# Order of the early constant and rank-weight loads, and the place of the PE waits around the gate-rank and gate projections in layer 0

A Trainium2 kernel in raw Bass, reviewed for correctness before it was run.

## The reference

~~~python
import math
import jax
import jax.numpy as jnp
from jax import lax
import numpy as np
D_MODEL = 1024
BATCH = 1
SEQ = 256
DEPTH = 2
MEM_LEN = 256
ROPE_THETA = 500000.0
ROPE_FRAC = 4
LN_EPS = 1e-5
NEG_INF = -1e30
DEEPNORM_ALPHA = (2 * DEPTH) ** 0.25
DEEPNORM_BETA = (8 * DEPTH) ** -0.25
A_HEADS = 4
A_QK_DIM = D_MODEL // 32
A_V_DIM = 2 * A_QK_DIM
A_QBLK = 128
B_HEADS = 6
B_HEAD_DIM = D_MODEL // 16
B_GROUPS = ((128, 1), (512, 4), (2048, 16))
C_HEADS = 4
C_K_DIM = 3 * D_MODEL // 64
C_V_DIM = 3 * D_MODEL // 32
C_GATE_RANK = 16
C_GATE_TAU = 16.0
C_CHUNK = 16
IN_SPLITS = (
    A_HEADS * 2 * A_QK_DIM, A_HEADS * 2 * A_QK_DIM, A_HEADS * A_V_DIM,
    B_HEADS * B_HEAD_DIM, B_HEADS * B_HEAD_DIM, B_HEADS * B_HEAD_DIM,
    C_HEADS * C_K_DIM, C_HEADS * C_K_DIM, C_HEADS * C_V_DIM, C_HEADS * C_V_DIM,
    C_GATE_RANK,
)
IN_BOUNDS = tuple(int(c) for c in np.cumsum((0,) + IN_SPLITS))
IN_COLS = IN_BOUNDS[-1]
VALUE_SLOTS = (2, 5, 8)
XA_HEADS = 4
XA_HEAD_DIM = D_MODEL // XA_HEADS
F_DENSE = ((8 * D_MODEL // 3 + 127) // 128) * 128
N_EXPERTS = 8
TOP_K = 2
F_MOE = 7 * D_MODEL // 2
N_DENSE = (DEPTH + 1) // 2
N_MOE = DEPTH // 2
kernel_name = 'hybrid_diff_dilated_gla_deepnorm_moe'
def layer_norm(x, g, b):
    xf = x.astype(jnp.float32)
    mu = xf.mean(-1, keepdims=True)
    var = jnp.square(xf - mu).mean(-1, keepdims=True)
    return ((xf - mu) * lax.rsqrt(var + LN_EPS) * g + b).astype(x.dtype)
def rms_norm(x, g):
    xf = x.astype(jnp.float32)
    return (xf * lax.rsqrt(jnp.mean(xf * xf, -1, keepdims=True) + LN_EPS) * g).astype(x.dtype)
def apply_partial_rope(x, positions):
    rot = x.shape[-1] // ROPE_FRAC
    inv_freq = ROPE_THETA ** (-jnp.arange(0, rot, 2, dtype=jnp.float32) / rot)
    ang = positions.astype(jnp.float32)[..., None] * inv_freq
    bshape = ang.shape[:2] + (1,) * (x.ndim - 3) + ang.shape[-1:]
    cos = jnp.cos(ang).reshape(bshape).astype(x.dtype)
    sin = jnp.sin(ang).reshape(bshape).astype(x.dtype)
    x1, x2, xp = x[..., :rot // 2], x[..., rot // 2:rot], x[..., rot:]
    return jnp.concatenate([x1 * cos - x2 * sin, x2 * cos + x1 * sin, xp], axis=-1)
def diff_attention(q, k, v, lam, lam_init, norm_g):
    bsz, seq, heads, _, dqk = q.shape
    nqb = seq // A_QBLK
    scale = dqk ** -0.5
    q_blocks = q.reshape(bsz, nqb, A_QBLK, heads, 2, dqk).transpose(1, 0, 2, 3, 4, 5)
    starts = jnp.arange(nqb, dtype=jnp.int32) * A_QBLK
    kpos = jnp.arange(seq, dtype=jnp.int32)
    def one_block(args):
        qb, start = args
        s = jnp.einsum('bqhmd,bkhmd->bhmqk', qb, k, preferred_element_type=jnp.float32) * scale
        qpos = start + jnp.arange(A_QBLK, dtype=jnp.int32)
        causal = kpos[None, :] <= qpos[:, None]
        p = jax.nn.softmax(jnp.where(causal, s, NEG_INF), axis=-1)
        a = p[:, :, 0] - lam * p[:, :, 1]
        return jnp.einsum('bhqk,bkhd->bqhd', a.astype(v.dtype), v)
    o = lax.map(one_block, (q_blocks, starts))
    o = o.transpose(1, 0, 2, 3, 4).reshape(bsz, seq, heads, v.shape[-1])
    return rms_norm(o, norm_g) * (1.0 - lam_init)
def dilated_group(q, k, v, window, dilation):
    bsz, seq, heads, dh = q.shape
    span = window // dilation
    sub_len = seq // dilation
    nb = -(-sub_len // span)
    pad = nb * span - sub_len
    def to_blocks(t):
        t = t.reshape(bsz, sub_len, dilation, heads, dh).transpose(0, 2, 3, 1, 4)
        t = jnp.pad(t, ((0, 0), (0, 0), (0, 0), (0, pad), (0, 0)))
        return t.reshape(bsz, dilation, heads, nb, span, dh)
    def with_prev(t):
        prev = jnp.pad(t, ((0, 0), (0, 0), (0, 0), (1, 0), (0, 0), (0, 0)))[:, :, :, :-1]
        return jnp.concatenate([prev, t], axis=4)
    qb = to_blocks(q)
    kk = with_prev(to_blocks(k))
    vv = with_prev(to_blocks(v))
    s = jnp.einsum('brhnqd,brhnkd->brhnqk', qb, kk, preferred_element_type=jnp.float32) * dh ** -0.5
    qi = jnp.arange(span)[:, None]
    ki = jnp.arange(2 * span)[None, :]
    dist = qi + span - ki
    band = (dist >= 0) & (dist <= span)
    has_prev = (jnp.arange(nb) > 0)[:, None, None] | (ki >= span)[None]
    valid = band[None] & has_prev
    s = jnp.where(valid, s, NEG_INF)
    m = s.max(-1, keepdims=True)
    p = jnp.exp(s - m)
    l = p.sum(-1, keepdims=True)
    o = jnp.einsum('brhnqk,brhnkd->brhnqd', (p / l).astype(v.dtype), vv)
    lse = (m + jnp.log(l))[..., 0]
    def from_blocks(t):
        t = t.reshape((bsz, dilation, heads, nb * span) + t.shape[5:])[:, :, :, :sub_len]
        t = jnp.moveaxis(t, 3, 1)
        return t.reshape((bsz, seq, heads) + t.shape[4:])
    return from_blocks(o), from_blocks(lse)
def dilated_attention(q, k, v):
    outs, lses = zip(*[dilated_group(q, k, v, w, r) for (w, r) in B_GROUPS])
    wts = jax.nn.softmax(jnp.stack(lses, axis=0), axis=0)
    return jnp.einsum('gbsh,gbshd->bshd', wts.astype(q.dtype), jnp.stack(outs, axis=0))
def gla_chunked(q, k, v, log_a):
    bsz, seq, heads, dk = q.shape
    dv = v.shape[-1]
    n = seq // C_CHUNK
    def to_chunks(t):
        return t.astype(jnp.float32).reshape(bsz, n, C_CHUNK, heads, t.shape[-1]).transpose(0, 3, 1, 2, 4)
    q, k, v, log_a = map(to_chunks, (q, k, v, log_a))
    q = q * dk ** -0.5
    b = jnp.cumsum(log_a, axis=3)
    causal = jnp.tril(jnp.ones((C_CHUNK, C_CHUNK), dtype=bool))
    diff = b[:, :, :, :, None, :] - b[:, :, :, None, :, :]
    decay = jnp.exp(jnp.where(causal[:, :, None], diff, NEG_INF))
    scores = jnp.einsum('bhnid,bhnjd,bhnijd->bhnij', q, k, decay)
    o_intra = jnp.einsum('bhnij,bhnjv->bhniv', scores, v)
    b_last = b[:, :, :, -1]
    u = jnp.einsum('bhncd,bhncv->bhndv', k * jnp.exp(b_last[:, :, :, None] - b), v)
    def step(state, inp):
        g, u_n = inp
        return jnp.exp(g)[..., None] * state + u_n, state
    init = jnp.zeros((bsz, heads, dk, dv), jnp.float32)
    _, s_prev = lax.scan(step, init, (jnp.moveaxis(b_last, 2, 0), jnp.moveaxis(u, 2, 0)))
    s_prev = jnp.moveaxis(s_prev, 0, 2)
    o_inter = jnp.einsum('bhncd,bhndv->bhncv', q * jnp.exp(b), s_prev)
    return (o_intra + o_inter).transpose(0, 2, 3, 1, 4).reshape(bsz, seq, heads, dv)
def hybrid_mixer(x, positions, w_in, lam_q1, lam_k1, lam_q2, lam_k2, lam_init,
                 diff_g, gla_wa2, gla_ba, gla_g, w_out):
    bsz, seq, _ = x.shape
    h = x @ w_in
    qa, ka, va, qb, kb, vb, qc, kc, vc, gc, rc = jnp.split(h, IN_BOUNDS[1:-1], axis=-1)
    qa = apply_partial_rope(qa.reshape(bsz, seq, A_HEADS, 2, A_QK_DIM), positions)
    ka = apply_partial_rope(ka.reshape(bsz, seq, A_HEADS, 2, A_QK_DIM), positions)
    va = va.reshape(bsz, seq, A_HEADS, A_V_DIM)
    f32 = jnp.float32
    lam = (jnp.exp(jnp.sum(lam_q1.astype(f32) * lam_k1.astype(f32)))
           - jnp.exp(jnp.sum(lam_q2.astype(f32) * lam_k2.astype(f32))) + lam_init)
    oa = diff_attention(qa, ka, va, lam, lam_init, diff_g)
    qb = apply_partial_rope(qb.reshape(bsz, seq, B_HEADS, B_HEAD_DIM), positions)
    kb = apply_partial_rope(kb.reshape(bsz, seq, B_HEADS, B_HEAD_DIM), positions)
    vb = vb.reshape(bsz, seq, B_HEADS, B_HEAD_DIM)
    ob = dilated_attention(qb, kb, vb)
    log_a = jax.nn.log_sigmoid((rc @ gla_wa2 + gla_ba).astype(f32)) / C_GATE_TAU
    oc = gla_chunked(qc.reshape(bsz, seq, C_HEADS, C_K_DIM), kc.reshape(bsz, seq, C_HEADS, C_K_DIM),
                     vc.reshape(bsz, seq, C_HEADS, C_V_DIM), log_a.reshape(bsz, seq, C_HEADS, C_K_DIM))
    oc = rms_norm(oc, gla_g).astype(x.dtype) * jax.nn.silu(gc.reshape(bsz, seq, C_HEADS, C_V_DIM))
    o = jnp.concatenate([oa.reshape(bsz, seq, -1), ob.reshape(bsz, seq, -1),
                         oc.reshape(bsz, seq, -1)], axis=-1)
    return o @ w_out
def memory_cross_attention(x, mem, wq, wkv, wo):
    bsz, seq, _ = x.shape
    q = (x @ wq).reshape(bsz, seq, XA_HEADS, XA_HEAD_DIM)
    k, v = jnp.split(mem @ wkv, 2, axis=-1)
    k = k.reshape(bsz, mem.shape[1], XA_HEADS, XA_HEAD_DIM)
    v = v.reshape(bsz, mem.shape[1], XA_HEADS, XA_HEAD_DIM)
    s = jnp.einsum('bqhd,bkhd->bhqk', q, k, preferred_element_type=jnp.float32) * XA_HEAD_DIM ** -0.5
    p = jax.nn.softmax(s, axis=-1)
    o = jnp.einsum('bhqk,bkhd->bqhd', p.astype(v.dtype), v).reshape(bsz, seq, D_MODEL)
    return o @ wo
def swiglu(x, w13, w2):
    gate, up = jnp.split(x @ w13, 2, axis=-1)
    return (jax.nn.silu(gate) * up) @ w2
def moe_swiglu(x, router, w13, w2):
    logits = (x @ router).astype(jnp.float32)
    top_vals, top_idx = lax.top_k(logits, TOP_K)
    top_w = jax.nn.softmax(top_vals, axis=-1)
    gates = jnp.einsum('bsk,bske->bse', top_w, jax.nn.one_hot(top_idx, N_EXPERTS, dtype=jnp.float32))
    out = jnp.zeros_like(x)
    for e in range(N_EXPERTS):
        out = out + gates[..., e:e + 1].astype(x.dtype) * swiglu(x, w13[e], w2[e])
    return out
def setup_inputs(seed: int = 0) -> dict:
    key = jax.random.key(seed)
    ks = jax.random.split(key, 28)
    def nrm(k, shape, scale):
        return jax.random.normal(k, shape, jnp.float32) * scale
    def gain(k, shape):
        return 1.0 + 0.02 * jax.random.normal(k, shape, jnp.float32)
    def bias(k, shape):
        return 0.02 * jax.random.normal(k, shape, jnp.float32)
    col_scale = np.ones((IN_COLS,), np.float32)
    for slot in VALUE_SLOTS:
        col_scale[IN_BOUNDS[slot]:IN_BOUNDS[slot + 1]] = DEEPNORM_BETA
    offset = jax.random.randint(ks[2], (BATCH, 1), 0, 4096, dtype=jnp.int32)
    positions = (offset + jnp.arange(SEQ, dtype=jnp.int32)[None, :]).astype(jnp.int32)
    ds = D_MODEL ** -0.5
    return {
        'x': nrm(ks[0], (BATCH, SEQ, D_MODEL), 1.0),
        'mem': nrm(ks[1], (BATCH, MEM_LEN, D_MODEL), 1.0),
        'positions': positions,
        'w_in': nrm(ks[3], (DEPTH, D_MODEL, IN_COLS), ds) * jnp.asarray(col_scale),
        'lam_q1': nrm(ks[4], (DEPTH, A_QK_DIM), 0.1),
        'lam_k1': nrm(ks[5], (DEPTH, A_QK_DIM), 0.1),
        'lam_q2': nrm(ks[6], (DEPTH, A_QK_DIM), 0.1),
        'lam_k2': nrm(ks[7], (DEPTH, A_QK_DIM), 0.1),
        'diff_norm_g': gain(ks[8], (DEPTH, A_V_DIM)),
        'gla_wa2': nrm(ks[9], (DEPTH, C_GATE_RANK, C_HEADS * C_K_DIM), C_GATE_RANK ** -0.5),
        'gla_ba': nrm(ks[10], (DEPTH, C_HEADS * C_K_DIM), 0.1),
        'gla_norm_g': gain(ks[11], (DEPTH, C_V_DIM)),
        'w_out': nrm(ks[12], (DEPTH, D_MODEL, D_MODEL), ds * DEEPNORM_BETA),
        'ln_mix_g': gain(ks[13], (DEPTH, D_MODEL)),
        'ln_mix_b': bias(ks[14], (DEPTH, D_MODEL)),
        'xa_wq': nrm(ks[15], (DEPTH, D_MODEL, D_MODEL), ds),
        'xa_wkv': jnp.concatenate([nrm(ks[16], (DEPTH, D_MODEL, D_MODEL), ds),
                                   nrm(ks[17], (DEPTH, D_MODEL, D_MODEL), ds * DEEPNORM_BETA)], axis=-1),
        'xa_wo': nrm(ks[18], (DEPTH, D_MODEL, D_MODEL), ds * DEEPNORM_BETA),
        'ln_xa_g': gain(ks[19], (DEPTH, D_MODEL)),
        'ln_xa_b': bias(ks[20], (DEPTH, D_MODEL)),
        'ffd_w13': nrm(ks[21], (N_DENSE, D_MODEL, 2 * F_DENSE), ds * DEEPNORM_BETA),
        'ffd_w2': nrm(ks[22], (N_DENSE, F_DENSE, D_MODEL), F_DENSE ** -0.5 * DEEPNORM_BETA),
        'moe_router': nrm(ks[23], (N_MOE, D_MODEL, N_EXPERTS), ds),
        'moe_w13': nrm(ks[24], (N_MOE, N_EXPERTS, D_MODEL, 2 * F_MOE), ds * DEEPNORM_BETA),
        'moe_w2': nrm(ks[25], (N_MOE, N_EXPERTS, F_MOE, D_MODEL), F_MOE ** -0.5 * DEEPNORM_BETA),
        'ln_ffn_g': gain(ks[26], (DEPTH, D_MODEL)),
        'ln_ffn_b': bias(ks[27], (DEPTH, D_MODEL)),
    }
def reference(x, mem, positions, w_in, lam_q1, lam_k1, lam_q2, lam_k2, diff_norm_g, gla_wa2, gla_ba,
              gla_norm_g, w_out, ln_mix_g, ln_mix_b, xa_wq, xa_wkv, xa_wo, ln_xa_g, ln_xa_b,
              ffd_w13, ffd_w2, moe_router, moe_w13, moe_w2, ln_ffn_g, ln_ffn_b):
    for l in range(DEPTH):
        lam_init = 0.8 - 0.6 * math.exp(-0.3 * l)
        mix = hybrid_mixer(x, positions, w_in[l], lam_q1[l], lam_k1[l], lam_q2[l], lam_k2[l], lam_init,
                           diff_norm_g[l], gla_wa2[l], gla_ba[l], gla_norm_g[l], w_out[l])
        x = layer_norm(DEEPNORM_ALPHA * x + mix, ln_mix_g[l], ln_mix_b[l])
        xa = memory_cross_attention(x, mem, xa_wq[l], xa_wkv[l], xa_wo[l])
        x = layer_norm(DEEPNORM_ALPHA * x + xa, ln_xa_g[l], ln_xa_b[l])
        if l % 2 == 0:
            f = swiglu(x, ffd_w13[l // 2], ffd_w2[l // 2])
        else:
            f = moe_swiglu(x, moe_router[l // 2], moe_w13[l // 2], moe_w2[l // 2])
        x = layer_norm(DEEPNORM_ALPHA * x + f, ln_ffn_g[l], ln_ffn_b[l])
    return x
_drawn_inputs = setup_inputs
def setup_inputs(seed=0):
    import zlib
    import numpy as np
    out = dict(_drawn_inputs(seed))
    spreads = {}
    factors = {'lam_q1': 5.85,
     'lam_k1': 2.85,
     'lam_q2': 8.0,
     'lam_k2': 4.877,
     'diff_norm_g': 23.648,
     'gla_wa2': 2.9,
     'gla_ba': 7.247,
     'gla_norm_g': 21.625}
    for name, (base, spread) in spreads.items():
        noise = np.random.default_rng([zlib.crc32(name.encode()), seed]).standard_normal(out[name].shape)
        drawn = base * np.exp(spread * noise) if base else spread * noise
        out[name] = jnp.asarray(drawn.astype(out[name].dtype))
    for name, factor in factors.items():
        out[name] = (out[name] * factor).astype(out[name].dtype)
    return out
~~~

## The kernel before

This version passed the check below.

Parts that the change does not touch are left out, as marked.

~~~python
import math
from contextlib import ExitStack
import numpy as np
import concourse.bass as bass
from concourse import mybir
F32 = mybir.dt.float32
I32 = mybir.dt.int32
F32R = mybir.dt.float32r
ALU = mybir.AluOpType
ACT = mybir.ActivationFunctionType
AX = mybir.AxisListType.X
P = 128
D = 1024
S = 256
T = S // P
KC = D // P
N = 512
DEPTH = 2
ALPHA = (2 * DEPTH) ** 0.25
EPS = 1e-5
NEG = -1e30
THETA = 500000.0
AH, AQ, AV = 4, 32, 64
BH, BD = 6, 64
CH, CK, CV, CR = 4, 48, 96, 16
TAU = 16.0
XH, XD = 4, 256
A_Q, A_K, A_VAL = 0, 256, 512
B_Q, B_K, B_VAL = 768, 1152, 1536
C_Q, C_K, C_VAL, C_G, C_RANK = 1920, 2112, 2304, 2688, 3072
IN_COLS = 3088
F_DENSE = 2816
NE, F_MOE = 8, 3584
EXTRA = 3
ROPE = 8
RAW_SLOTS = 7
DENSE_SLOTS = 5
SPLIT_SLOTS = 3
RAW_ORDER = (6, 4, 0, 1, 2, 5, 3)
HALF = KC * N // 2
IN_P, KV_P, OUT_P, Q_P, O_P = 6, 4, 2, 2, 2
MIX_PANELS = IN_P + KV_P + OUT_P + Q_P + O_P
FFN_CHUNKS = -(-F_DENSE // N)
# ... lines 44 to 46 left out
DENSE_HALVES = [(l, n, g) for l in range(DEPTH) for n in range(L1 if l == 0 else MIX_PANELS)
                for g in range(1 if n == L1 - 1 else 2)]
SPLIT_HALVES = [(l, n, g) for l, n, g in DENSE_HALVES if not IN_P <= n < IN_P + KV_P]
HALF_AT = {name: i for i, name in enumerate(DENSE_HALVES)}
SPLIT_AT = {name: i for i, name in enumerate(SPLIT_HALVES)}
HIGH_SLOTS = 5
LAST_SLOTS = 4
# ... lines 54 to 73 left out
HIGH_HOME = high_homes()
HIGH_BEFORE = {name: max((m for m in SPLIT_HALVES[:i] if HIGH_HOME[m] == HIGH_HOME[name]), default=None)
               for i, name in enumerate(SPLIT_HALVES)}
MOE_PAIRS = F_MOE // N
ITEM_HALVES = 6 * MOE_PAIRS
UNITS = 7
TURNED_AT = [4 * n + 11 for n in range(MOE_PAIRS - 1)] + [35]
GATHERED_AT = [37, 40]
SCATTERED_AT = [4, 5, 10, 11]
ADDED_AT = [7, 8, 13, 14]
EXTRAS_AT = [8, 11, 15, 19, 23]
LEVELS = 7
GSTEPS = LEVELS + 2
MAGIC = 1.5 * 2.0 ** 23
# ... lines 88 to 113 left out
def bass_decoder(nc, a, out):
    ctx = ExitStack()
    with ctx:
        def sb(name, shape, dt=F32):
            return ctx.enter_context(nc.sbuf_tensor(name, shape, dt))
        def sem(name):
            return ctx.enter_context(nc.semaphore(name))
        with ExitStack() as scope:
            ring_r = scope.enter_context(nc.sbuf_tensor("ring_r", [P, RAW_SLOTS, HALF], F32R))
# ... lines 123 to 154 left out
        with ExitStack() as scope:
            def sbe(name, shape, dt=F32):
                return scope.enter_context(nc.sbuf_tensor(name, shape, dt))
# ... lines 158 to 172 left out
        with ExitStack() as scope:
            def twin(name, shape):
                return scope.enter_context(nc.sbuf_tensor(name, shape, F32R))
# ... lines 176 to 223 left out
        wa2 = sb("wa2", [CR, DEPTH, CH * CK])
        w_rank = sb("w_rank", [P, DEPTH, KC, CR])
        pos_i = sb("pos_i", [P, T], I32)
        pos = sb("pos", [P, T])
# ... lines 228 to 242 left out
        ps = ctx.enter_context(nc.psum_tensor("ps", [P, 8, N], F32))
        x_in, mem_in = sem("x_in"), sem("mem_in")
        x_rest, rank_in = sem("x_rest"), sem("rank_in")
        first_in, first_hi = sem("first_in"), sem("first_hi")
        warm_set = sem("warm_set")
        pos_in, const_in = sem("pos_in"), sem("const_in")
        ln_in = sem("ln_in")
        dense_in = [sem(f"dense_in{s}") for s in range(DENSE_SLOTS)]
# ... lines 251 to 314 left out
        CONSTS = 13
        POWERS = 3 + 3 * T
        KV_ACT, KV_DVE = 6, 2
        TURN = {"x0": 0, "mem": 1}
        for l in range(DEPTH):
            for n, name in enumerate(("mix", "x1", "q", "xa", "x2", "x3")):
                TURN[name, l] = 2 + 6 * l + n
        def acc_use(l, n):
            return l * L1_ACC + (n if n < IN_P else n - KV_P)
        def w_panel(l, n):
            def cols(w, c0, width=N):
                return w.rearrange("(c p) n -> p c n", p=P)[:, :, c0:c0 + width]
            for w, count in ((a["w_in"][l], IN_P), (a["xa_wkv"][l], KV_P), (a["w_out"][l], OUT_P),
                             (a["xa_wq"][l], Q_P), (a["xa_wo"][l], O_P)):
                if n < count:
                    return cols(w, n * N)
                n -= count
            if n < 2 * FFN_CHUNKS:
                width = min(N, F_DENSE - n // 2 * N)
                return cols(a["ffd_w13"][0], (n % 2) * F_DENSE + n // 2 * N, width)
            n -= 2 * FFN_CHUNKS
            r0, r1 = 4 * n, min(4 * n + 4, F_DENSE // P)
            return a["ffd_w2"][0].rearrange("(c p) n -> p c n", p=P)[:, r0:r1, :]
        def dense_src(l, n, g):
            src = w_panel(l, n)
            c = 2 if n >= L1 - W2_P else 4
            return src[:, c * g:c * (g + 1), :]
        def dense_view(buffer, l, n, g):
            _, c, w = dense_src(l, n, g).shape
            return buffer[:, 0:c * w].rearrange("p (c n) -> p c n", c=c)
        def raw_half(l, n, g):
            return dense_view(ring[:, HALF_AT[l, n, g] % DENSE_SLOTS, :], l, n, g)
        def high_half(l, n, g):
            home = HIGH_HOME[l, n, g]
            return high_split[home] if home in high_split else dense_view(high[home], l, n, g)
        def as_high(view, l, n, g):
            return view.rearrange("p (s t) n -> p s t n", s=2) if HIGH_HOME[l, n, g] in high_split else view
        def high_chunk(l, n, g, c):
            view = high_half(l, n, g)
            return view[:, c // 2, c % 2, :] if HIGH_HOME[l, n, g] in high_split else view[:, c, :]
        def low_half(l, n, g):
            return dense_view(ring_r[:, HALF_AT[l, n, g] % DENSE_SLOTS, :], l, n, g)
        def half_view(buffer, q, slots):
            return buffer[:, q % slots, :].rearrange("p (c n) -> p c n", c=4 if q < 4 * MOE_PAIRS else 2)
        def piece_bank(i):
            return (1, 1, 5, 7, 5, 2, 3, 1)[i]
        def piece_out(i):
            n, t = divmod(i, 2)
            if n < 2:
                return kT[:, 2 * i:2 * i + 2, :].rearrange("p c s -> p (c s)")
            return v_mem[:, t, (n - 2) * N:(n - 1) * N]
        def score_view(u, i):
            if u < 4:
                return ps[:, 4 + i, 0:P * (u % 2 + 1)]
            j, t = divmod(i, 2)
            return ps[:, 4 + 2 * j, P * t:P * (2 * t + 1)]
        def logit_bank(t):
            return 2 * (acc_use(DEPTH - 1, MIX_PANELS - O_P) % 2) + 1 if t else 4
        def wait_used(engine, index):
            l, n, g = DENSE_HALVES[index]
            if n == L1 - 1:
                engine.wait_ge(w2_ready, T)
            elif g == 0 or n >= L1 - W2_P:
                own = sum(1 for m, k, c in DENSE_HALVES[:index + 1] if (c == 0 or k >= L1 - W2_P) and k != L1 - 1)
                engine.wait_ge(dense_used, own)
            elif IN_P <= n < IN_P + KV_P:
                engine.wait_ge(kv_psum, 2 * KV_P * l + 2 * (n - IN_P) + 2)
            else:
                u = acc_use(l, n)
                engine.wait_ge(acc_ready[2 * (u % 2) + 1], u // 2 + 1)
        def level_bank(s):
            return 5 if s % 2 else 7
        def cross_bank(t, i):
            return ps[:, 4 + 2 * t + i // 2, i % 2 * S:(i % 2 + 1) * S]
        block = ctx.enter_context(nc.Block())
        @block.sync
        def _(sp):
            def load_x(t, signal):
                sp.dma_start(x[:, t, :], a["x"][0].rearrange("(t p) d -> p t d", p=P)[:, t, :]).then_inc(signal, 16)
            load_x(0, x_in)
            sp.dma_start(ident, a["square"][:, 0, :]).then_inc(x_in, 16)
            sp.dma_start(raw_half(*SPLIT_HALVES[0])[:, 0:2, :], dense_src(*SPLIT_HALVES[0])[:, 0:2, :])\
                .then_inc(first_in, 16)
            sp.dma_start(raw_half(*SPLIT_HALVES[0])[:, 2:4, :], dense_src(*SPLIT_HALVES[0])[:, 2:4, :])\
                .then_inc(dense_in[0], 16)
            load_x(1, x_rest)
            def load_constants():
                for dst, src in (
                    (square[:, 1:4, :], a["square"][:, 1:4, :]),
                    (mask_a[:, :, :], a["mask_a"]), (mask_b[:, :, :], a["mask_b"]), (level[:, :, :], a["level"]),
                    (lamv[:, :, 0, :], a["lam_q1"].unsqueeze(0).to_broadcast([P, DEPTH, AQ])),
                    (lamv[:, :, 1, :], a["lam_k1"].unsqueeze(0).to_broadcast([P, DEPTH, AQ])),
                    (lamv[:, :, 2, :], a["lam_q2"].unsqueeze(0).to_broadcast([P, DEPTH, AQ])),
                    (lamv[:, :, 3, :], a["lam_k2"].unsqueeze(0).to_broadcast([P, DEPTH, AQ])),
                    (g_a[:, :, :], a["diff_norm_g"].unsqueeze(0).to_broadcast([P, DEPTH, AV])),
                    (g_c[:, :, :], a["gla_norm_g"].unsqueeze(0).to_broadcast([P, DEPTH, CV])),
                    (ba[:, :, :], a["gla_ba"].unsqueeze(0).to_broadcast([P, DEPTH, CH * CK])),
                    (wa2[:, :, :], a["gla_wa2"].rearrange("l r n -> r l n")),
                    (w_router[:, :, :], a["moe_router"][0].rearrange("(c p) e -> p c e", p=P)),
                ):
                    sp.dma_start(dst, src).then_inc(const_in, 16)
            def load_ln(k):
                l, s = divmod(k, 3)
                g, b = (("ln_mix_g", "ln_mix_b"), ("ln_xa_g", "ln_xa_b"), ("ln_ffn_g", "ln_ffn_b"))[s]
                if k:
                    sp.wait_ge(ln_done, T * k)
                for n, w in enumerate((g, b)):
                    sp.dma_start(ln_gb[:, n, :], a[w][l:l + 1, :].to_broadcast([P, D])).then_inc(ln_in, 16)
            def dense(l, n):
                for g in range(1 if n == L1 - 1 else 2):
                    at = HALF_AT[l, n, g]
                    if at == 0:
                        continue
                    if at >= DENSE_SLOTS:
                        wait_used(sp, at - DENSE_SLOTS)
                    sp.dma_start(raw_half(l, n, g), dense_src(l, n, g)).then_inc(dense_in[at % DENSE_SLOTS], 16)
            for l in range(DEPTH):
                for n in range(L1 if l == 0 else MIX_PANELS):
                    dense(l, n)
                    if l == 0 and n == 1:
                        sp.dma_start(mem_tok, a["mem"][0].rearrange("(t p) d -> p t d", p=P)).then_inc(mem_in, 16)
                    if l == 0 and n == 2:
                        load_constants()
                    if l == 0 and n in (2, 4):
                        m = n // 2 - 1
                        sp.dma_start(w_rank[:, m, :, :], a["w_in"][m].rearrange("(c p) n -> p c n", p=P)[:, :, C_RANK:])\
                            .then_inc(rank_in, 16)
                    if n == IN_P + KV_P + OUT_P - 1:
                        load_ln(3 * l)
                    if n == MIX_PANELS - 1:
                        load_ln(3 * l + 1)
                    if l == 0 and n == MIX_PANELS - 1:
                        for m, w in enumerate(("ln_xa_g", "ln_xa_b")):
                            sp.dma_start(ln_cols[:, m, :], a[w][DEPTH - 1].rearrange("(c p) -> p c", p=P),
                                         allow_slow_non_contiguous=True).then_inc(cols_in, 16)
                    if n == L1 - 1:
                        load_ln(3 * l + 2)
            def item_half(q, i, e):
                if q < 4 * MOE_PAIRS:
                    c0 = (q // 2 % 2) * F_MOE + q // 4 * N
                    r = 4 * (q % 2)
                    src = a["moe_w13"][0, e].rearrange("(c p) n -> p c n", p=P)[:, r:r + 4, c0:c0 + N]
                else:
                    r = 2 * (q - 4 * MOE_PAIRS)
                    src = a["moe_w2"][0, e].rearrange("(c p) n -> p c n", p=P)[:, r:r + 2, :]
                slot = ring[:, RAW_ORDER[q % RAW_SLOTS], :].rearrange("p (c n) -> p c n", c=4 if q < 4 * MOE_PAIRS else 2)
                sp.dma_start(slot, src).then_inc(raw_in[q % RAW_SLOTS], 16)
            def item_halves(i, e, first=0):
                for q in range(first, ITEM_HALVES):
                    if first and q == first + 6:
                        load_ln(5)
                    sp.wait_ge(lo_ready, ITEM_HALVES * i + (q - RAW_SLOTS + 1))
                    item_half(q, i, e)
            for q, slot in enumerate(RAW_ORDER):
                if slot < DENSE_SLOTS:
                    wait_used(sp, max(i for i in range(len(DENSE_HALVES)) if i % DENSE_SLOTS == slot))
                elif slot == DENSE_SLOTS:
                    wait_used(sp, max(HALF_AT[name] for name in SPLIT_HALVES if HIGH_HOME[name] == "ring"))
                else:
                    sp.wait_ge(gla_out, T * DEPTH)
                item_half(q, 0, 0)
            item_halves(0, 0, RAW_SLOTS)
            with sp.Fori(1, NE) as i:
                item_halves(i, i)
            sp.wait_ge(table_ready, 1)
            n_items = sp.value_load(table_i[0:1, 0:1], min_val=NE, max_val=NE + EXTRA)
            with sp.If(n_items > NE):
                with sp.Fori(NE, n_items) as i:
                    e = sp.value_load(table_i[0:1, bass.ds(i - (NE - 1), 1)], min_val=0, max_val=NE - 1)
                    item_halves(i, e)
            for m, (t, at) in enumerate(((0, slice(0, D)), (1, slice(0, N)), (1, slice(N, D)))):
                sp.wait_ge(ln_done, T * 5 + m + 1)
                sp.dma_start(out[0].rearrange("(t p) d -> p t d", p=P)[:, t, at], acc[:, t, at]).then_inc(out_done, 16)
            sp.wait_ge(out_done, 16 * 3)
        @block.gpsimd
        def _(pool):
            pool.memset(above[:, 0, :, :, :], 1.0).then_inc(warm_set, 1)
            pool.memset(mhalf[:, :], -0.5).then_inc(pstep, 1)
            pool.memset(cpad[:, :, :, CK:64], 0.0).then_inc(pstep, 1)
            pool.wait_ge(pstep, 2)
            def clear(parity):
                pool.memset(qk[:, parity, :, :], 0.0).then_inc(zeros_ready, 1)
            def power(k, c):
                pool.wait_ge(var_ready, k + 1)
                pool.tensor_tensor(rstd[:, c], var[:, c], mhalf[:, c], ALU.pow).then_inc(rstd_ready, 1)
            for l in range(DEPTH):
                pool.wait_ge(scores_ready, UNITS * l + 1)
                clear(1)
                power(POWERS * l, slice(0, 8))
                pool.wait_ge(gate_silu, l + 1)
                for t in range(T):
                    gate = h[:, t, C_G:C_RANK].rearrange("p (h k) -> p h k", h=CH)
                    pool.tensor_tensor(gate, gate, g_c[:, l, :].unsqueeze(1).to_broadcast([P, CH, CV]), ALU.mult)\
                        .then_inc(gate_scaled, 1)
                pool.wait_ge(pv_done, UNITS * (l + 1))
                clear(0)
                for t in range(T):
                    power(POWERS * l + 1 + t, slice(4 * t, 4 * t + 4))
                for n in range(3 * T):
                    power(POWERS * l + 3 + n, slice(n % T, n % T + 1))
        @block.scalar
        def _(act):
            step = [0]
            def done(ins):
                step[0] += 1
                ins.then_inc(sstep, 1)
                act.wait_ge(sstep, step[0])
            def take(l, n, t, dst, signal):
                u = acc_use(l, n)
                b = 2 * (u % 2) + t
                act.wait_ge(acc_ready[b], u // 2 + 1)
                act.copy(dst, ps[:, b, :]).then_inc(signal, 1)
                act.wait_ge(signal, signal_count[signal.name] + 1)
                signal_count[signal.name] += 1
                act.sem_inc(acc_taken[b], 1)
            signal_count = {h_act.name: 0, q_act.name: 0}
            def turn(m, dst, tiles=range(T)):
                for t in tiles:
                    b = 2 * t
                    act.wait_ge(tp_ready[b], m + 1)
                    act.copy(dst[:, 0:4, t * P:(t + 1) * P],
                             ps[:, 4 + b, :].rearrange("p (c s) -> p c s", c=4)).then_inc(tp_taken[b], 1)
# ... lines 537 to 581 left out
            for l in range(DEPTH):
                for n in range(IN_P):
# ... lines 584 to 590 left out
                    if n == 1:
                        act.wait_ge(rank_in, 16 * (l + 1))
                        act.copy(wr_hi, w_rank[:, l, :, :]).then_inc(wr_high, 1)
                    if l == 0 and n == 1:
                        turn(TURN["mem"], memT)
                    if n == 2:
                        act.wait_ge(rankT_psum, l + 1)
# ... lines 598 to 632 left out
                for u in range(UNITS):
# ... lines 634 to 649 left out
                    if u == 5:
                        act.activation(dec, dec, ACT.Exp, scale=-1.0).then_inc(dec_exp, 1)
                act.activation(h[:, :, C_G:C_RANK], h[:, :, C_G:C_RANK], ACT.Silu).then_inc(gate_silu, 1)
                split_high(1)
                take_piece(l, 5)
# ... lines 655 to 795 left out
        def _(dve):
# ... lines 797 to 913 left out
            for l in range(DEPTH):
                lam_init = 0.8 - 0.6 * math.exp(-0.3 * l)
                for n in range(IN_P):
# ... lines 917 to 923 left out
                    if n == 1:
                        dve.wait_ge(wr_high, l + 1)
                        dve.tensor_tensor(wr_lo, w_rank[:, l, :, :], wr_hi.bitcast(F32), ALU.subtract).then_inc(wr_ready, 1)
                    if l == 0 and n == 1:
                        turn(TURN["mem"], memT)
                        dve.wait_ge(const_in, 16 * CONSTS)
                    if n == 1:
                        lv = lamv[:, l, :, :].rearrange("p (m two) k -> p m two k", two=2)
# ... lines 932 to 979 left out
                def masked_max(u):
                    U = UNITS * l + u
# ... lines 982 to 1102 left out
                for t in range(T):
# ... lines 1104 to 1108 left out
                    dve.wait_ge(gate_scaled, T * l + t + 1)
                    done(dve.tensor_tensor(oc, oc, h[:, t, C_G:C_RANK], ALU.mult))
                    dve.sem_inc(mixed, 1)
                turn_split(TURN["mix", l], (0,))
# ... lines 1113 to 1406 left out
        def _(pe):
            def turn_tile(m, src, t):
                for g in range(2):
# ... lines 1410 to 1415 left out
                    ins.then_inc(tp_ready[b], 1)
            def turned(m, t):
                for b in (2 * t, 2 * t + 1):
                    pe.wait_ge(tp_taken[b], m + 1)
            HI_LO = ((0, 0), (1, 0), (0, 1))
# ... lines 1421 to 1430 left out
            STEPS = 24
# ... lines 1432 to 1434 left out
                for t in tiles:
                    b = 2 * (u % 2) + t
                    if u >= 2 and steps[0] == 0:
                        pe.wait_ge(acc_taken[b], u // 2)
                    for step in steps:
                        g, m, c = step // 12, step // 4 % 3, step % 4
                        if t == 0 and c == 0:
                            part_ready(l, n, g, m)
                        p, q = HI_LO[m]
                        k = 4 * g + c
                        if p == 1 and MIX_PANELS - O_P <= n < MIX_PANELS:
                            lhs = xa_lo[t][:, k, :]
                        else:
                            lhs = (x_hi, x_lo)[p][:, k, t * P:(t + 1) * P]
                        weights = low_half(l, n, g)[:, c, :] if q else high_chunk(l, n, g, c)
                        ins = pe.matmul(ps[:, b, 0:w], lhs, weights, start=(step == 0), stop=(step == STEPS - 1))
                        if t == T - 1 and step == 11:
                            ins.then_inc(dense_used, 1)
                    if steps[-1] == STEPS - 1:
                        ins.then_inc(acc_ready[b], 1)
            def gemm_pair(l, n, t):
                gemm(l, n, (t,))
                gemm(l, n + 1, (t,))
            def piece(l, i, chunks=range(KC)):
                n, t = divmod(i, 2)
                if chunks[0] == 0:
                    if i == 0:
                        pe.wait_ge(acc_taken[1], acc_use(l, 4) // 2 + 1)
                    if i == 1:
                        pe.wait_ge(kv_act, KV_ACT * l + 1)
                    if i == 4:
                        pe.wait_ge(kv_act, KV_ACT * l + 2)
                    if i == 7:
                        pe.wait_ge(dilated_taken, l + 1)
                for step in chunks:
                    if n < 2:
                        block, c0 = divmod(step, 4)
                        parts = (2 * c0, 2 * c0 + 1)
                    else:
                        parts = (step,)
                    for k in parts:
                        g, c = divmod(k, 4)
                        if c == 0 and t == 0 and (n >= 2 or block == 0):
                            raw_ready(l, IN_P + n, g)
                        weights = raw_half(l, IN_P + n, g)[:, c, :]
                        if n < 2:
                            ins = pe.matmul(ps[:, piece_bank(i), block * S:(block + 1) * S],
                                            weights[:, (2 * t + block) * P:(2 * t + block + 1) * P], memT[:, k, :],
                                            start=(k == 0), stop=(k == KC - 1))
                        else:
                            ins = pe.matmul(ps[:, piece_bank(i), :], memT[:, k, t * P:(t + 1) * P], weights,
                                            start=(k == 0), stop=(k == KC - 1))
                        if k == 3 and t == 1 and (n >= 2 or block == 1):
                            ins.then_inc(dense_used, 1)
                if chunks[-1] == KC - 1:
                    ins.then_inc(kv_psum, 1)
            def keep_warm(count):
                warm = above[:, 0, :, :, :].rearrange("p t e f -> p (t e f)")
                for _ in range(count):
                    pe.matmul(ps[:, 0, 0:P], warm, warm, start=True, stop=True)
            pe.wait_ge(warm_set, 1)
            keep_warm(7)
            pe.wait_ge(x_in, 32)
            turn_tile(TURN["x0"], x, 0)
            keep_warm(3)
            for l in range(DEPTH):
                if l == 0:
                    pe.wait_ge(tp_taken[0], TURN["x0"] + 1)
                    gemm(l, 0, (0,), (0, 1, 4, 5))
                    pe.wait_ge(dense_hi, 1)
                    gemm(l, 0, (0,), (2, 3, 6, 7))
                    pe.wait_ge(x_rest, 16)
                    turn_tile(TURN["x0"], x, 1)
                    gemm(l, 0, (0,), range(8, 12))
                    pe.wait_ge(tp_taken[2], TURN["x0"] + 1)
                    gemm(l, 0, (1,), range(12))
                    pe.wait_ge(tp_taken[1], TURN["x0"] + 1)
                    gemm(l, 0, (0,), range(12, STEPS))
                    pe.wait_ge(tp_taken[3], TURN["x0"] + 1)
                    gemm(l, 0, (1,), range(12, STEPS))
                    gemm(l, 1)
                else:
                    turned(TURN["x3", l - 1], 0)
                    gemm(l, 0, (0,))
                    gemm(l, 1, (0,), range(16))
                    pe.wait_ge(ln_done, T * 3 * l)
                    turn_tile(TURN["x3", l - 1], x, 1)
                    gemm(l, 1, (0,), range(16, STEPS))
                    turned(TURN["x3", l - 1], 1)
                    gemm_pair(l, 0, 1)
                if l == 0:
                    pe.wait_ge(mem_in, 16)
                    for t in range(T):
                        turn_tile(TURN["mem"], mem_tok, t)
                gemm(l, 2)
                if l == 0:
                    for t in range(T):
                        turned(TURN["mem"], t)
                    pe.wait_ge(const_in, 16 * CONSTS)
                pe.wait_ge(wr_ready, l + 1)
                for m, (p, q) in enumerate(HI_LO):
                    for k in range(KC):
                        ins = pe.matmul(ps[0:CR, 4, 0:S], (wr_hi, wr_lo)[q][:, k, :], (x_hi, x_lo)[p][:, k, :],
                                        start=(m == 0 and k == 0), stop=(m == 2 and k == KC - 1))
                ins.then_inc(rankT_psum, 1)
                gemm(l, 3)
                pe.wait_ge(rankT_sb, l + 1)
                for t in range(T):
                    ins = pe.matmul(ps[:, 5, t * CH * CK:(t + 1) * CH * CK], rankT[:, t * P:(t + 1) * P], wa2[:, l, :],
                                    start=True, stop=True)
                ins.then_inc(z_psum, 1)
                def turn_heads(r, bank):
                    for c in range(2):
                        blk = 2 * r + c
                        for t in range(T):
                            if blk < 4:
                                src = h[:, t, blk * P:(blk + 1) * P]
                            elif blk < 10:
                                src = h[:, t, B_Q + (blk - 4) * P:B_Q + (blk - 3) * P]
                            else:
                                src = cpad[:, t, 2 * (blk - 10):2 * (blk - 9), :].rearrange("p h k -> p (h k)")
                            ins = pe.transpose(ps[:, bank, (2 * c + t) * P:(2 * c + t + 1) * P], src, ident)
                    return ins
                gemm(l, 4)
                pe.wait_ge(decay_ready, l + 1)
                turn_heads(7, 6).then_inc(decT_psum, 1)
                gemm(l, 5)
                pe.wait_ge(rope_done, l + 1)
                pe.wait_ge(decT_sb, l + 1)
                for r in range(7):
                    b = r % 4
                    if r == 5:
                        pe.wait_ge(cqk_ready, 2 * (l + 1))
                    if r >= 4:
                        pe.wait_ge(tr_sb[b], 2 * l + 1)
                    turn_heads(r, 4 + b).then_inc(tr_psum[b], 1)
                piece(l, 0, range(0, 1))
                pe.wait_ge(acc_taken[0], acc_use(l, 4) // 2 + 1)
                for b in (2, 3):
                    pe.wait_ge(acc_taken[b], acc_use(l, 5) // 2 + 1)
                for b in range(4):
                    pe.wait_ge(tr_sb[b], (2 if b < 3 else 1) * (l + 1))
                def scores(u):
                    pe.wait_ge(score_taken, 4 * (UNITS * l + u)) if u or l else None
                    for i in range(4):
                        if u < 4:
                            t, blk, r0, rn = u % 2, u // 2, AQ * i, AQ
                            q, k = tr[:, blk, :], tr[:, 2 + blk, :]
                        else:
                            t, blk, r0, rn = i % 2, u - 4, BD * (i // 2), BD
                            q, k = tr[:, 4 + blk, :], tr[:, 7 + blk, :]
                        w = P * (t + 1)
                        ins = pe.matmul(score_view(u, i), q[r0:r0 + rn, t * P:(t + 1) * P], k[r0:r0 + rn, 0:w],
                                        start=True, stop=True)
                    ins.then_inc(scores_ready, 1)
                def turn_probs(u):
                    U = UNITS * l + u
                    if u < 4:
                        pe.wait_ge(diff_ready, 4 * l + u + 1)
                    else:
                        pe.wait_ge(probs_ready, U + 1)
                    if U:
                        pe.wait_ge(turn_taken, U)
                    for t in range(T):
                        if u < 4 and t != u % 2:
                            continue
                        for j in range(2):
                            src = s4[:, u % 2, 2 * j + (0 if u < 4 else t), :]
                            for kt in range(t + 1):
                                blk = j * (t + 1) + kt
                                ins = pe.transpose(ps[:, 2 + t, blk * P:(blk + 1) * P], src[:, kt * P:(kt + 1) * P], ident)
                    ins.then_inc(turn_ready, 1)
                def values(u):
                    pe.wait_ge(turn_taken, UNITS * l + u + 1)
                    if u == 4:
                        pe.wait_ge(oa_taken, l + 1)
                        pe.wait_ge(kv_dve, KV_DVE * l + 1)
                    for t in range(T):
                        if u < 4 and t != u % 2:
                            continue
                        for j in range(2):
                            if u < 4:
                                hd = 2 * (u // 2) + j
                                o, v0 = ps[:, 0, t * S + AV * hd:t * S + AV * (hd + 1)], A_VAL + AV * hd
                            else:
                                hd = 2 * (u - 4) + j
                                o, v0 = ps[:, 1 - t, BD * hd:BD * (hd + 1)], B_VAL + BD * hd
                            for kt in range(t + 1):
                                ins = pe.matmul(o, pT[:, 2 * t + j * (t + 1) + kt, :], h[:, kt, v0:v0 + AV],
                                                start=(kt == 0), stop=(kt == t))
                    ins.then_inc(pv_done, 1)
                scores(0)
                piece(l, 0, range(1, 2))
                scores(1)
                piece(l, 0, range(2, 4))
                for u in range(UNITS):
                    if u == 0:
                        piece(l, 0, range(4, 6))
                    elif u == 1:
                        piece(l, 1, range(0, 2))
                    elif u == 2:
                        piece(l, 1, range(4, 6))
                    elif u == 3:
# ... lines 1638 to 1726 left out
                piece(l, 7, range(6, 8))
                turned(TURN["mix", l], 0)
                gemm_pair(l, IN_P + KV_P, 0)
                turned(TURN["mix", l], 1)
                pe.wait_ge(kv_act, KV_ACT * (l + 1))
                gemm(l, IN_P + KV_P, (1,))
# ... lines 1733 to 1740 left out
                def cross_scores(t, heads=range(XH)):
                    turned(TURN["q", l], t)
                    for i in heads:
                        for c in range(2):
# ... lines 1745 to 1766 left out
                def turn_x(name, norm, t):
                    pe.wait_ge(ln_done, T * norm + t + 1)
                    turn_tile(TURN[name, l], x, t)
                turned(TURN["x1", l], 0)
                gemm(l, q_p, (0,))
                gemm(l, q_p + 1, (0,), range(18))
                turn_x("x1", 3 * l, 1)
                gemm(l, q_p + 1, (0,), range(18, STEPS))
                turned(TURN["x1", l], 1)
                gemm(l, q_p, (1,), range(6))
                turn_q(0)
# ... lines 1778 to 1785 left out
                cross_scores(1, range(2, XH))
                turned(TURN["xa", l], 0)
                gemm(l, o_p, (0,))
                cross_turn(1)
# ... lines 1790 to 1793 left out
                gemm(l, o_p + 1, (0,), range(15, STEPS))
                turned(TURN["xa", l], 1)
                if l == 0:
                    gemm(l, o_p, (1,))
                    turn_x("x2", 3 * l + 1, 0)
                    gemm(l, o_p + 1, (1,))
                    turned(TURN["x2", l], 0)
                    def turn_chunk(m):
                        for t in range(T):
# ... lines 1803 to 1809 left out
                    for n in range(FFN_CHUNKS):
                        if n == 0:
                            gemm(l, MIX_PANELS, (0,))
                            turn_x("x2", 3 * l + 1, 1)
                            gemm(l, MIX_PANELS + 1, (0,))
                            turned(TURN["x2", l], 1)
                            gemm_pair(l, MIX_PANELS, 1)
                        else:
# ... lines 1818 to 2029 left out
_INS = ["x", "mem", "positions", "w_in", "lam_q1", "lam_k1", "lam_q2", "lam_k2", "diff_norm_g", "gla_wa2", "gla_ba",
        "gla_norm_g", "w_out", "ln_mix_g", "ln_mix_b", "xa_wq", "xa_wkv", "xa_wo", "ln_xa_g", "ln_xa_b",
        "ffd_w13", "ffd_w2", "moe_router", "moe_w13", "moe_w2", "ln_ffn_g", "ln_ffn_b"]
def kernel(**inputs):
# ... lines 2034 to 2039 left out
    for name, value in given.items():
        arrays[f"in_{name}_dram"] = value
        args[name] = nc.dram_tensor(f"in_{name}_dram", value.shape, mybir.dt.from_np(value.dtype),
                                    kind="ExternalInput").ap()
    result = nc.dram_tensor("out_0_dram", (1, S, D), F32, kind="ExternalOutput").ap()
# ... lines 2045 to 2048 left out
~~~

## The change

The change shortens the start of layer 0. The constants and the first layer's rank weights are now queued right after the first half of panel 2, ahead of the first ring-slot wait, instead of behind a half that must wait for its slot. On the PE, the waits for the memory turn and the constants move from before the rank projection to just before the `wa2` matmuls. The rank projection and `gemm(l, 3)` can then start once the rank weights are split.

~~~diff
--- before.py
+++ after.py
@@ -412,8 +412,11 @@
                     (wa2[:, :, :], a["gla_wa2"].rearrange("l r n -> r l n")),
                     (w_router[:, :, :], a["moe_router"][0].rearrange("(c p) e -> p c e", p=P)),
                 ):
                     sp.dma_start(dst, src).then_inc(const_in, 16)
+            def load_rank(l):
+                sp.dma_start(w_rank[:, l, :, :], a["w_in"][l].rearrange("(c p) n -> p c n", p=P)[:, :, C_RANK:])\
+                    .then_inc(rank_in, 16)
             def load_ln(k):
                 l, s = divmod(k, 3)
                 g, b = (("ln_mix_g", "ln_mix_b"), ("ln_xa_g", "ln_xa_b"), ("ln_ffn_g", "ln_ffn_b"))[s]
                 if k:
@@ -427,19 +430,18 @@
                         continue
                     if at >= DENSE_SLOTS:
                         wait_used(sp, at - DENSE_SLOTS)
                     sp.dma_start(raw_half(l, n, g), dense_src(l, n, g)).then_inc(dense_in[at % DENSE_SLOTS], 16)
+                    if (l, n, g) == (0, 2, 0):
+                        load_constants()
+                        load_rank(0)
             for l in range(DEPTH):
                 for n in range(L1 if l == 0 else MIX_PANELS):
                     dense(l, n)
                     if l == 0 and n == 1:
                         sp.dma_start(mem_tok, a["mem"][0].rearrange("(t p) d -> p t d", p=P)).then_inc(mem_in, 16)
-                    if l == 0 and n == 2:
-                        load_constants()
-                    if l == 0 and n in (2, 4):
-                        m = n // 2 - 1
-                        sp.dma_start(w_rank[:, m, :, :], a["w_in"][m].rearrange("(c p) n -> p c n", p=P)[:, :, C_RANK:])\
-                            .then_inc(rank_in, 16)
+                    if l == 0 and n == 4:
+                        load_rank(1)
                     if n == IN_P + KV_P + OUT_P - 1:
                         load_ln(3 * l)
                     if n == MIX_PANELS - 1:
                         load_ln(3 * l + 1)
@@ -1526,20 +1528,20 @@
                     pe.wait_ge(mem_in, 16)
                     for t in range(T):
                         turn_tile(TURN["mem"], mem_tok, t)
                 gemm(l, 2)
-                if l == 0:
-                    for t in range(T):
-                        turned(TURN["mem"], t)
-                    pe.wait_ge(const_in, 16 * CONSTS)
                 pe.wait_ge(wr_ready, l + 1)
                 for m, (p, q) in enumerate(HI_LO):
                     for k in range(KC):
                         ins = pe.matmul(ps[0:CR, 4, 0:S], (wr_hi, wr_lo)[q][:, k, :], (x_hi, x_lo)[p][:, k, :],
                                         start=(m == 0 and k == 0), stop=(m == 2 and k == KC - 1))
                 ins.then_inc(rankT_psum, 1)
                 gemm(l, 3)
                 pe.wait_ge(rankT_sb, l + 1)
+                if l == 0:
+                    for t in range(T):
+                        turned(TURN["mem"], t)
+                    pe.wait_ge(const_in, 16 * CONSTS)
                 for t in range(T):
                     ins = pe.matmul(ps[:, 5, t * CH * CK:(t + 1) * CH * CK], rankT[:, t * P:(t + 1) * P], wa2[:, l, :],
                                     start=True, stop=True)
                 ins.then_inc(z_psum, 1)
~~~

## The check

The check is the build for the chip, then a run in the instruction-level simulator with its race detector on. The run must end, and the outputs must be finite and agree with the reference within bounds. The ways it can end:

A. it passes
B. a data race: two accesses to the same memory (SBUF, PSUM or DRAM) that nothing orders, a PSUM bank conflict among them
C. a semaphore race: a wait that different increments can meet, or an increment or clear that is not ordered with a wait and can change what the wait sees
D. deadlock or hang: instructions wait on each other for ever, whether the build finds the cycle, the simulator stops, or the run times out
E. NaN or inf turns up in an output or on the way
F. wrong values: finite, but they differ from the reference by more than the check allows
G. a read of memory that was never written or still holds another tile's data, or an access out of bounds
H. the build refuses the kernel: no space, an operand or instruction that the hardware rules do not allow, or a check of the builder such as low-precision accumulation
I. the chip stops the program with an error

## The review, before the run

**SP queue.** `HALF_AT[0, 2, 0]` is 4, the last half loaded without `wait_used`, since `DENSE_SLOTS` is 5. Constants and `load_rank(0)` now follow it and no longer sit behind the wait of half 5. The condition is true once, so `const_in` still reaches 16 * 13.

`rank_in` still gets 16 from layer 0 and 16 from layer 1. `load_rank(1)` keeps its place after panel 4, whose second half waits for `dense_used` 3. The layer 0 load only moves earlier, so sharing this semaphore is no worse than before. The constants and `w_rank` show no earlier reader or writer that the old position protected, though some allocations are not shown.

**Deadlock.** ACT's `rank_in` wait and DVE's `const_in` wait are fed sooner. PE's moved `turned` waits need only the ACT and DVE turns of `mem`, and its moved `const_in` wait needs the constant loads. Those turns need `tp_ready`, which PE signals before `gemm(l, 2)`. No cycle appears.

**wa2 and bank 5.** The z matmul still follows `const_in`, `turned(TURN["mem"], t)` and `rankT_sb`. Its read of `wa2` and its write of bank 5 are safe. Banks 6 and 7 are first reused later still.

**Bank 4, the place that deserves the least trust.** `turn_tile(TURN["mem"], mem_tok, 0)` fills `ps[:, 4 + b]` for b = 0 and 1, which are banks 4 and 5. ACT empties bank 4 in `turn(TURN["mem"], memT)` with `act.copy(dst[:, 0:4, ...], ps[:, 4 + b, :]...)` and signals `tp_taken[0]`.

The rank projection writes `ps[0:CR, 4, 0:S]` with `start=True`, in that same bank and inside its first quadrant. Before the change, `turned(TURN["mem"], 0)` required `tp_taken[0] >= 2` ahead of this write. That wait now comes after the write.

The remaining guard is `pe.wait_ge(wr_ready, l + 1)`:
- ACT at n == 1 waits `rank_in`, copies `wr_hi` and increments `wr_high`. Only then does it run `turn(TURN["mem"], memT)`.
- DVE waits `wr_high`, subtracts into `wr_lo` and increments `wr_ready`. Only then does it run its own turn.

`wr_ready` therefore proves only that ACT reached the instruction before its read of bank 4. `wr_lo` covers 128 elements per partition, while ACT's copy covers 512. If the rank weights are what PE waits for, PE can write bank 4 during ACT's copy. The `rankT_sb` wait does imply ACT has passed, but it follows the write.

**Could `gemm(l, 2)` supply the order?** It waits `acc_taken[0]` and `acc_taken[1]` at 1, which is panel 0 being taken. It also waits for panel 2's high and low parts. Only a panel 2 high split placed in ACT's program after the memory turn would order the read before the write. That code is not shown. With five high slots, splitting a panel ahead, before panel 1 is taken, is the likelier design. A long `gemm(l, 2)` makes a real overlap less likely but orders nothing.

The Trainium skill's PSUM page says that a PE write against a ScalarE read in one bank and quadrant is a collision, even at different addresses. Here the addresses also overlap: partitions 0 to 15, columns 0 to 255.

**Layer 1.** No `mem` turn exists there and the removed waits were under `l == 0`, so nothing changes.

**Numerics, shapes and legality.** The same matmuls, operands and accumulation flags are issued. No new instruction form or allocation appears.

Chances: A 25%, B 68%, C 2%, D 1%, E 0.5%, F 2%, G 1%, H 0.3%, I 0.2%.

Forecast: B

## The result

The version failed with a data race.

~~~text
PsumBankConflict: PSUM bank conflict (core 0): PE WRITE(ps) and the earlier Activation READ(ps) both use PSUM bank 4, partitions 0-31, and nothing orders them: the earlier instruction is Activation instruction #20 and engine PE is only synchronized with Activation instructions through #19. Two engines may not access one 2048-byte PSUM bank within the same 32-partition quadrant at the same time, reads included and whether or not their bytes overlap (here partitions 0-127 on Activation and 0-15 on PE): the bank is one single-ported RAM per partition and the hardware does not arbitrate. On trn2 the NEFF runs to completion and NRT reports TRAINIUM_NC_ERROR_TYPE_PSUM_COLLISION (NRT_EXEC_COMPLETED_WITH_ERR, code 1004), a colliding read can return corrupted data and a colliding Activation or DVE write is mostly dropped; measured for every pairing of a PE write, an Activation read or write and a DVE read or write in one block, clean across quadrants and across banks. Order the two with a semaphore wait, or put them on different banks. (neuron-cc's scheduler fences such pairs, in a pass concourse does not run; Tile serializes the accesses to each PSUM bank.)
Prior Instruction I-1191 : ACT TensorCopy wait:S[tp_ready0]>=2 out=[dt.float32@memT_set:[[2048, 128], [256, 4], [1, 128]]] in=[dt.float32@ps_set+2048:[[4096, 128], [1, 512]]]  update:S[tp_taken0]++1
Current Instruction I-4644 :  PE Matmult wait:S[wr_ready]>=1 out=[dt.float32@ps_set+2048:[[4096, 16], [1, 256]]] in=[dt.float32r@xT_r_set:[[2048, 128], [1, 256]], dt.float32r@wr_split_set:[[256, 128], [1, 16]]] start_tensor_calc=True stop_tensor_calc=False tile_size=(128, 32) tile_position=(0, 0) 
~~~

## The repair

A later version passed the same check. Against the failing version:

~~~diff
--- before.py
+++ after.py
@@ -1523,18 +1523,20 @@
                     turn_tile(TURN["x3", l - 1], x, 1)
                     gemm(l, 1, (0,), range(16, STEPS))
                     turned(TURN["x3", l - 1], 1)
                     gemm_pair(l, 0, 1)
                 if l == 0:
                     pe.wait_ge(mem_in, 16)
                     for t in range(T):
                         turn_tile(TURN["mem"], mem_tok, t)
                 gemm(l, 2)
+                if l == 0:
+                    pe.wait_ge(tp_taken[0], TURN["mem"] + 1)
                 pe.wait_ge(wr_ready, l + 1)
                 for m, (p, q) in enumerate(HI_LO):
                     for k in range(KC):
                         ins = pe.matmul(ps[0:CR, 4, 0:S], (wr_hi, wr_lo)[q][:, k, :], (x_hi, x_lo)[p][:, k, :],
                                         start=(m == 0 and k == 0), stop=(m == 2 and k == KC - 1))
                 ins.then_inc(rankT_psum, 1)
                 gemm(l, 3)
                 pe.wait_ge(rankT_sb, l + 1)
                 if l == 0:
~~~

## Why

The fault is the move of `turned(TURN["mem"], t)` past the rank projection in PE's layer 0 code. Among the later users of the turn banks, that wait protected two that come soon after it. Bank 5 is written by the `wa2` matmuls and bank 4 by the rank projection. The new place still precedes the first and now follows the second.

`turn_tile(TURN["mem"], mem_tok, 0)` fills banks 4 and 5. ACT reads bank 4 out with `act.copy(dst[:, 0:4, t * P:(t + 1) * P], ps[:, 4 + b, :]...)` at b = 0 and increments `tp_taken[0]`. The tool's prior instruction is this copy. It writes `memT`, reads `ps_set+2048`, and waits `tp_ready0` >= 2, which is `TURN["mem"] + 1`. With 512 columns to a bank, element 2048 is the start of bank 4.

The current instruction writes the same offset on 16 partitions and 256 columns from `xT_r` and `wr_split`, with `start_tensor_calc=True`. That is the first matmul into `ps[0:CR, 4, 0:S]`.

Its printed wait is `wr_ready` >= 1. At l == 0 and n == 1, ACT first runs `act.copy(wr_hi, w_rank[:, l, :, :]).then_inc(wr_high, 1)` and then `turn(TURN["mem"], memT)`. DVE waits for `wr_high`, subtracts, and increments `wr_ready`. So `wr_ready` carries PE's knowledge of ACT as far as the `wr_hi` copy and no further.

The message gives PE's knowledge as "through #19" and the read as "#20". In the shown code the `wr_hi` copy stands directly before the turn's first copy, so it fits #19. The numbering itself is not printed. The message also settles that no wait in `gemm(l, 2)` supplied a later ACT instruction.

Before the change, `turned(TURN["mem"], 0)` held PE until `tp_taken[0]` reached 2, and that ordered the pair.

The repair adds `pe.wait_ge(tp_taken[0], TURN["mem"] + 1)` under `l == 0`, ahead of the rank projection. By the numbering in `TURN`, tile 0 of `x0` accounts for one increment of `tp_taken[0]`, in code that is not shown, and ACT's bank 4 copy of `mem` makes the second. On that numbering the value 2 means that the bank 4 copy of `mem` has completed. This is a true order of read before write, so it cures the fault and does not merely quiet the check.

One semaphore is enough at that place because the rank projection writes only bank 4 and `gemm(l, 3)` writes banks 2 and 3. The waits for banks 5, 6 and 7 and for `const_in` stay after `gemm(l, 3)`, ahead of the `wa2` matmuls. The later `turned(TURN["mem"], 0)` repeats the `tp_taken[0]` wait harmlessly.

The SP part of the change, with `load_rank`, the earlier `load_constants()` and `load_rank(1)` after panel 4, is not the cause. The repair leaves those lines as they are and passes. They change when the rank weights arrive, and so perhaps how close the two accesses come, but not whether anything orders them. The move of the `const_in` wait is likewise kept and harmless: neither the rank projection nor `gemm(l, 3)` reads a constant. Layer 1 has no `mem` turn, and all these waits are under `l == 0`.

The evidence does not settle whether the ACT copy and the PE write overlapped in simulated time. The message complains of the missing order and calls the ACT read the earlier one.

## On a chip

Yes, whenever the two accesses meet in time: the Trainium skill's PSUM page reports a PE write against a ScalarE read in one bank and quadrant as `PSUM_COLLISION` with status 1004 and wrong data in the read, which here feeds `memT`. The bytes also overlap on partitions 0 to 15, so a write that came ahead of the copy would put rank values into `memT`. Whether the timing brings them together on a chip is not run.

## The review in hindsight

The review named the pair, the bank and the missing wait, and chose the right letter. The deciding step was to ask what each moved wait had protected at its old place: "That wait now comes after the write." It then checked the surviving guard link by link and found that ACT increments `wr_high` before it starts the turn, so `wr_ready` cannot cover the bank 4 read.

It left one path open, through `gemm(l, 2)`, because the split code was not printed. It judged that path unlikely to help. The message confirms this: PE was synchronized with ACT only through the instruction before the read.

One sentence is loose. `wr_ready` proves that ACT completed the `wr_hi` copy, which is more than that it "reached the instruction before its read". The conclusion is unaffected.

## What to carry to other kernels

When a wait is moved later, list every write and read it used to precede, bank by bank, and find for each one that now runs ahead of it another wait that covers it. A semaphore covers another engine at most up to the instruction that raised it, so compare that instruction's place in the engine's program with the access to be protected. If that list shows that a single bank needs the early order, consider an early wait on that bank's semaphore with the others left late, as the repair here does, and check that nothing running before the late waits touches what they guard.
